# A change to a kernel

A Trainium2 kernel in raw Bass. Each change is traced through the code before it is run; then its result is given, and at the end why.

## The inputs

From the reference program:

~~~python
D_MODEL = 1024
BATCH = 1
SEQ = 512
DEPTH = 1
N_MEM = 256
D_MIX = D_MODEL
D_MLSTM = D_MIX // 2
N_MLSTM_HEADS = 4
MLSTM_HEAD_DIM = D_MLSTM // N_MLSTM_HEADS
MLSTM_CHUNK = 128
CONV_WIDTH = 5
D_GMLP = D_MIX - D_MLSTM
N_GMLP_GROUPS = 4
GMLP_GROUP_DIM = D_GMLP // N_GMLP_GROUPS
GMLP_CHUNK = 128
N_GATES = 4 * N_MLSTM_HEADS
PROJ_COLS = 4 * D_MLSTM + N_GATES + 2 * D_GMLP
N_XATTN_HEADS = 4
XATTN_HEAD_DIM = D_MODEL // N_XATTN_HEADS
N_EXPERT_GROUPS = 4
EXPERTS_PER_GROUP = 8
N_EXPERTS = N_EXPERT_GROUPS * EXPERTS_PER_GROUP
TOP_K_IN_GROUP = 2
D_EXPERT = D_MODEL // 2
MOE_BLOCK = 128
RMS_EPS = 1e-6
LN_EPS = 1e-5
NEG_INIT = -1e30
DEPTH_2 = 2
N_BRANCH = 4
BRANCH_WIDTH = 256
HEAD_DIM = 64
N_HEADS = BRANCH_WIDTH // HEAD_DIM
MLA_Q_RANK = 256
MLA_KV_RANK = 128
MLA_NOPE_DIM = 64
MLA_ROPE_DIM = 32
MLA_V_DIM = BRANCH_WIDTH // N_HEADS
ROPE_BASE = 10000.0
CONV_CH = BRANCH_WIDTH
CONV_WIDTH_2 = 31
FORGET_BIAS_INIT = 3.0
Q_BLOCK = 128
N_GROUPS = 4
TOP_K = 2
def setup_inputs(seed=0):
    out = dict(first_inputs(seed))
    for name, value in second_inputs(seed + 1).items():
        if name != "x":
            out[name + "_2"] = value
    return out
def setup_inputs(seed=0):
    import zlib
    import numpy as np
    out = dict(_drawn_inputs(seed))
    spreads = {}
    factors = {'conv_b': 4.621,
     'ln_v_b': 3.822,
     'b_rg': 3.634,
     'b_re': 4.284,
     'b_gate_2': 8.0,
     'b_forget_2': 64.0,
     'mla_q_norm_2': 8.0,
     'mla_kv_norm_2': 8.0,
     'conv_b_2': 5.443,
     'conv_ln_g_2': 8.0,
     'conv_ln_b_2': 7.07,
     'b_router_group_2': 6.294,
     'b_router_expert_2': 5.291}
    for name, (base, spread) in spreads.items():
        noise = np.random.default_rng([zlib.crc32(name.encode()), seed]).standard_normal(out[name].shape)
        drawn = base * np.exp(spread * noise) if base else spread * noise
        out[name] = jnp.asarray(drawn.astype(out[name].dtype))
    for name, factor in factors.items():
        out[name] = (out[name] * factor).astype(out[name].dtype)
    return out
~~~

## The kernel

This version passes the check below. Parts that the changes do not touch are left out, as marked.

~~~python
from contextlib import ExitStack
import numpy as np
import concourse.bass as bass
from concourse import mybir
from concourse.alu_op_type import AluOpType as ALU
P = 128
F32 = mybir.dt.float32
F32R = mybir.dt.float32r
HI, LO = 0, 1
I32 = mybir.dt.int32
U32 = mybir.dt.uint32
ACT = mybir.ActivationFunctionType
AX_X = mybir.AxisListType.X
BIG = 1e30
D = 1024
S = 512
DC = D // P
TT = S // P
NE = 32
NG = 4
EPG = NE // NG
SLOTS = 64
# ... lines 23 to 30 left out
    def sb(self, name, shape, dtype=F32, side=None):
        return self.stack.enter_context(self.nc.sbuf_tensor(f"{self.name}_{name}", shape, dtype, side=side))
    def sem(self, name):
        handle = self.nc.alloc_semaphore(f"{self.name}_{name}")
        self.sems.append(handle)
        return handle
# ... lines 37 to 44 left out
        self.engine, self.semaphore, self.count = engine, semaphore, 0
# ... lines 46 to 49 left out
def cols(ap, n):
    return ap.unsqueeze(len(ap.shape)).to_broadcast(list(ap.shape) + [n])
class Item:
    def __init__(self, chunk, operands, rows, n, engine, out):
        self.chunk, self.operands, self.rows, self.n, self.engine, self.out = chunk, operands, rows, n, engine, out
WIDTH = 256
FIRST = 4
def dense(nc, name, k, chunks, items, raw_ring=3, side=None, before=None, act_side=None, pe_side=None, banks=8,
          act_item=None, sp_side=None):
    ps = k["ps"]
# ... lines 60 to 62 left out
    nth, counts = [], {"act": 0, "dve": 0}
# ... lines 64 to 178 left out
def by_token(chunk, hT, t, a, b, engine, out, kc=DC):
    return Item(chunk, lambda w: [(hT[:, p, c, t * P:(t + 1) * P], w[:, q, c, a:b]) for c in range(kc) for p, q in PARTS],
                P, b - a, engine, out)
def by_feature(chunk, hT, a, engine, out, n=S, kc=DC):
    return Item(chunk, lambda w: [(w[:, p, c, a:a + P], hT[:, q, c, 0:n]) for c in range(kc) for p, q in PARTS],
                P, n, engine, out)
class TurnSplit:
    def __init__(self, nc, k, tiles, src, dst, n, factor=None, bias=None, spare=None):
        self.nc, self.k, self.tiles, self.src, self.dst, self.n, self.factor = nc, k, tiles, src, dst, n, factor
        self.bias, self.spare = bias, spare
# ... lines 189 to 193 left out
        return self.k["ps"][:, c, 0:self.tiles * P]
# ... lines 195 to 197 left out
                last = self.nc.tensor.transpose(self.bank(c)[:, t * P:(t + 1) * P], self.src(t, c), self.k["ident"][:])
            last.then_inc(self.full, 1)
    def high(self, act, c):
        act.wait_ge(self.full, c + 1)
        scale = 1.0 if self.factor is None else self.factor[:, c:c + 1]
        high = self.dst[:, HI, c, :]
        if self.bias is None:
            self.nc.scalar.activation(high, self.bank(c), ACT.Identity, scale=scale).then_inc(self.high_ready, 1)
# ... lines 206 to 210 left out
        bias = self.bias[:, c:c + 1]
        self.nc.scalar.activation(high, self.bank(c), ACT.Identity, scale=scale, bias=bias).then_inc(self.high_ready, 1)
        act.wait_ge(self.high_ready, c + 1)
        self.nc.scalar.activation(self.spare[:, c, :], high, ACT.Identity, scale=-1.0, bias=bias).then_inc(self.away_ready, 1)
    def low(self, dve, c):
        vec = self.nc.vector
# ... lines 217 to 236 left out
class Split:
# ... lines 238 to 243 left out
    def high(self, act, c):
        self.nc.scalar.activation(self.dst[:, HI, c, :], self.src[:, c, :], ACT.Identity,
                                  scale=self.factor).then_inc(self.high_ready, 1)
# ... lines 247 to 250 left out
def turn_split(nc, name, k, tiles, src, dst, n, factor=None):
    turned = TurnSplit(nc, k, tiles, src, dst, n, factor)
# ... lines 253 to 266 left out
def plain(nc, out, gain=None):
# ... lines 268 to 274 left out
def rms_rows(nc, name, parts, eps, loads=()):
    with Stage(nc, name) as st:
# ... lines 277 to 280 left out
        with nc.Block() as block:
# ... lines 282 to 288 left out
            def _(act):
# ... lines 290 to 293 left out
                act.sem_inc(squared, 1)
# ... lines 295 to 315 left out
        self.column, self.mask, self.row, self.shift, self.add = column, mask, row, shift, add
# ... lines 317 to 323 left out
def attention(nc, name, k, kind, units, query, key, value, out, dv, scale, branches=None):
    ps, ident, vec, sca = k["ps"], k["ident"], nc.vector, nc.scalar
    U = len(units)
    late = 1 if kind in ("stick", "mlstm") else 0
    with Stage(nc, name) as st:
# ... lines 329 to 342 left out
        t_full = st.sem("turned")
# ... lines 344 to 360 left out
        with nc.Block() as block:
# ... lines 362 to 400 left out
            def _(act):
# ... lines 402 to 404 left out
                for n in range(steps):
# ... lines 406 to 408 left out
                    if n < U:
# ... lines 410 to 412 left out
                        if kind in ("softmax", "decayed"):
                            wait(act, t_full, n - 1)
                            src = buf(lg, n) if u.mask is not None else scores(n)
                            sca.activation(buf(pr, n), src, ACT.Exp, bias=nm[:, n:n + 1],
                                           scale=scale if kind == "softmax" else 1.0,
# ... lines 418 to 422 left out
                        else:
# ... lines 424 to 426 left out
                            sca.activation(buf(tmp, n), buf(tmp, n), ACT.Ln, bias=1.0).then_inc(mid, 1)
# ... lines 428 to 433 left out
                    if kind != "stick" and 0 <= m < U:
# ... lines 435 to 437 left out
                        sca.activation(prT[:, m % 2, 0:w_], ps[:, 2 + m % 2, 0:w_], ACT.Identity).then_inc(wt_ready, 1)
# ... lines 439 to 544 left out
    vec, sca = nc.vector, nc.scalar
# ... lines 546 to 599 left out
class ExpertRing:
    def __init__(self, nc, st, w_gate_up, w_down, ff, early):
        self.st, self.w_gate_up, self.w_down, self.ff = st, w_gate_up, w_down, ff
# ... lines 603 to 605 left out
        order = [(s, m) for s in range(self.n) for m in range(2)]
        self.early, self.late = order[:early], order[early:]
    def place(self, parts):
        for s, m in parts:
            if m == 0:
                self.gu[s] = self.st.sb(f"gate_up{s}", [P, 2, DC, self.ff], side="right")
            else:
                self.wd[s] = self.st.sb(f"down{s}", [P, self.ff // P, D], side="right")
# ... lines 614 to 623 left out
    def back(self, j):
        per = 2 * DC * self.ff // (TT * D)
        flat = self.gu[j // per][:].rearrange("p m c f -> p (m c f)")
        a = j % per * TT * D
        return flat[:, a:a + TT * D].rearrange("p (t d) -> p t d", t=TT)
class Router:
# ... lines 630 to 635 stand in the diff
        self.gidxf = st.sb("gidxf", [P, TT, 1])
        self.emax = st.sb("emax", [P, TT, 8])
        self.eidxf = st.sb("eidxf", [P, TT, 2])
        self.hot = st.sb("hot", [P, 2, TT, NE])
        self.both = st.sb("both", [P, TT, NE])
# ... lines 641 to 647 stand in the diff
    TURNS, TAIL = NE // RING, NE % RING
    HALF = FF // 2
# ... lines 650 to 656 stand in the diff
        xT = st.sb("xT", [P, DC, SLOTS])
        at_blk = xT[:].rearrange("p c s -> p (c s)")[:, 0:2 * TT * TABLE].rearrange("p (j t b) -> p j t b", j=2, t=TT)
        arena = st.sb("arena", [P, 2, D])
        landing, gathered = arena[0:SLOTS], arena[SLOTS:P, 0]
        if finish is not None:
            finish_rows = st.sb("finish_rows", [P, 2, D])
            finish_landed = st.sem("finish_landed")
        hot, both, gpad, gmax, emax = router.hot, router.both, router.gpad, router.gmax, router.emax
        silu = st.sb("silu", [P, 2, HALF])
        hid = st.sb("hid", [P, 2, HALF])
        hidT = st.sb("hidT", [P, NF, SLOTS])
# ... lines 668 to 671 left out
        nblk = st.sb("nblk", [P, 3, NE])
        ends = st.sb("ends", [P, 3, NE])
        slot = st.sb("slot", [P, TT, NE])
        picked = st.sb("picked", [P, 2, TT, NE])
# ... lines 676 to 679 left out
        table = st.sb("table", [1, 2, NE], I32)
        pair_table = st.sb("pair_table", [1, 1], I32)
        part = st.sb("part", [P, 4, TABLE])
        tokcol = st.sb("tokcol", [SLOTS, TABLE], U32)
        choicecol = st.sb("choicecol", [P, TABLE], U32)
        choicecur = [st.sb(f"choicecur{n}", [P, 1], U32) for n in range(2)]
        tokcur = [st.sb(f"tokcur{n}", [SLOTS, 1], U32) for n in range(2)]
# ... lines 687 to 690 left out
        table_ready = st.sem("table_ready")
        hot_slots_ready = st.sem("hot_slots_ready")
        tokT_ready = st.sem("tokT_ready")
        tokcol_ready = st.sem("tokcol_ready")
# ... lines 695 to 700 stand in the diff
        turned = st.sem("turned")
        xT_scaled = st.sem("xT_scaled")
        xT_ready = st.sem("xT_ready")
# ... lines 704 to 716 left out
        if norm.out is not None:
            norm_rows = ring.gu[2][:].rearrange("p m c f -> p (m c f)")[:, 0:2 * D].rearrange("p (n d) -> p n d", n=2)
            norm_rows_landed, finished, out_stored = (st.sem(n) for n in ("norm_rows_landed", "finished", "out_stored"))
        ps_turn = ps[:, 0, :]
        ps_gu = [ps[:, 1 + q, 0:HALF] for q in range(2)]
        ps_hid = [ps[:, 3 + q, 0:HF * SLOTS] for q in range(2)]
        ps_y = ps[:, 5, :]
        ps_tok = ps[:, 6, 0:TABLE]
        def blocks_of(eng, e):
            return eng.value_load(table[0:1, 0, bass.ds(e, 1)], min_val=1, max_val=S // SLOTS)
        def pairs_of_blocks(eng):
            return eng.value_load(pair_table[0:1, 0:1], min_val=1, max_val=MAX_BLOCKS // 2)
        with nc.Block() as block:
            @block.sync
            def _(sp):
                if finish is not None:
                    for n in range(2):
                        sp.dma_start(finish_rows[:, n], finish[n].partition_broadcast(P)).then_inc(finish_landed, 16)
                ring.load_first(sp, ring.late)
                sp.wait_ge(table_ready, 2)
# ... lines 737 to 751 left out
                for t in range(TT):
                    for j in range(2):
                        a = 2 * S * j + 2 * P * t
                        sp.dma_start(ring.back(j)[:, t, :], y_dram[a:a + 2 * P].rearrange("(p h) d -> p (h d)", p=P)
                                     ).then_inc(back_landed[j * TT + t], 16)
                    if norm.out is not None and t == 0:
                        for n in range(2):
                            sp.dma_start(norm_rows[:, n], norm.rows[n].partition_broadcast(P)).then_inc(norm_rows_landed, 16)
                if norm.out is not None:
                    for t in range(TT):
                        sp.wait_ge(finished, t + 1)
                        sp.dma_start(norm.out[t * P:(t + 1) * P], x[:, t, :]).then_inc(out_stored, 16)
                    sp.wait_ge(out_stored, 16 * TT)
            @block.tensor
            def _(pe):
                pe.wait_ge(hot_slots_ready, 1)
                for j in range(2):
                    for t in range(TT):
                        for q in range(2):
# ... lines 771 to 777 stand in the diff
                    for c in range(1, DC):
                        last = nc.tensor.transpose(ps_turn[:, c * SLOTS:(c + 1) * SLOTS], gathered[:, c * P:(c + 1) * P],
                                                   here)
                    last.then_inc(turned, 1)
                def turn_hid(g, q):
                    pe.wait_ge(hid_ready, g * 2 + (q + 1))
                    for f in range(HF):
                        last = nc.tensor.matmul(ps_hid[q][:, f * SLOTS:(f + 1) * SLOTS],
# ... lines 786 to 793 stand in the diff
                    pe.wait_ge(ring.landed[s][0], (turn_ + 1) * 16)
                    with pe.Fori(0, blocks_of(pe, turn_ * RING + s)):
                        g = pe.snap(done)
                        pe.wait_ge(xT_ready, g + 1)
                        for q in range(2):
                            span = slice(q * HALF, (q + 1) * HALF)
                            for c in range(DC):
                                nc.tensor.matmul(ps_gu[q][0:SLOTS], xT[:, c, :], ring.gu[s][:, 0, c, span],
                                                 start=c == 0, stop=c == DC - 1)
                                last = nc.tensor.matmul(ps_gu[q][SLOTS:P], xT[:, c, :], ring.gu[s][:, 1, c, span],
# ... lines 804 to 806 left out
                        pe.wait_ge(rows_staged, g + 2)
                        turn()
                        turn_hid(g, 1)
                        pe.wait_ge(ring.landed[s][1], (turn_ + 1) * 16)
                        pe.wait_ge(y_copied, g + 1)
                        for f in range(NF):
                            if f % HF == 0:
                                pe.wait_ge(hidT_ready, g * 2 + (f // HF + 1))
                            for h in range(2):
                                last = nc.tensor.matmul(ps_y[h * SLOTS:(h + 1) * SLOTS], hidT[:, f, :],
                                                        ring.wd[s][:, f, h * 512:(h + 1) * 512],
# ... lines 818 to 821 left out
                    for s in range(RING):
                        expert(turn_, s)
                for s in range(TAIL):
# ... lines 825 to 830 stand in the diff
                done = act.alloc_register(f"{name}_done")
                act.reg_mov(done, 0)
                with act.Fori(0, NE) as e:
                    with act.Fori(0, blocks_of(act, e)):
                        g = act.snap(done)
                        for q in range(2):
                            act.wait_ge(gu_ready, g * 2 + (q + 1))
                            nc.scalar.activation(silu[SLOTS:P, q], ps_gu[q][0:SLOTS], ACT.Silu).then_inc(silu_ready, 1)
# ... lines 839 to 844 left out
                sca.activation(added[:, 5, 0:1], k["ones"][:, 0:1], ACT.Sqrt)
                junk = ring.back(1)
                def square(t):
                    act.wait_ge(centred, t + 1)
                    sca.activation(junk[:, t, :], x[:, t, :], ACT.Square,
                                   bias=added[:, 1, t:t + 1] if norm.centre else 0.0,
                                   accum_out=added[:, 2, t:t + 1]).then_inc(squared, 1)
                def rescale(t):
                    act.wait_ge(factors_ready, t + 1)
                    if norm.centre:
                        sca.activation(x[:, t, :], x[:, t, :], ACT.Identity, scale=added[:, 4, t:t + 1],
                                       bias=added[:, 5, t:t + 1]).then_inc(normed, 1)
                    else:
                        sca.activation(x[:, t, :], x[:, t, :], ACT.Identity, scale=added[:, 4, t:t + 1]).then_inc(normed, 1)
# ... lines 859 to 866 left out
            def _(dve):
                link = Chain(dve, chain)
                vec = nc.vector
                def rounded(out, src, scale, shift, least=0.0):
                    link(vec.tensor_scalar(out[0], src, scale, shift, ALU.mult, ALU.add))
                    link(vec.tensor_scalar(out[1], out[0], ROUND, None, ALU.add))
                    link(vec.tensor_scalar(out[2], out[1], -ROUND, least, ALU.add, ALU.max))
                    return out[2]
                dve.sem_inc(y_copied, 1)
                vec.tensor_tensor(diff[:, 0:TT * NG].rearrange("p (t g) -> p t g", t=TT), gpad[:, :, 0:NG],
# ... lines 877 to 883 stand in the diff
                link(vec.tensor_tensor(slot[:], ps[:, 7, 0:TT * NE].rearrange("p (t e) -> p t e", e=NE),
                                       ends[:, 2:3].to_broadcast([P, TT, NE]), ALU.add))
                for j in range(2):
                    link(vec.tensor_tensor(picked[:, j], slot[:], hot[:, j], ALU.mult))
                link(vec.tensor_reduce(slotf[:], picked[:].rearrange("p j t e -> p (j t) e"), AX_X, ALU.add))
                in_block = rounded([blk[:, n] for n in range(3)], slotf[:], 1.0 / SLOTS, 0.5 / SLOTS - 0.5)
                link(vec.scalar_tensor_tensor(pos[:], in_block, -float(SLOTS), slotf[:], ALU.mult, ALU.add))
                vec.tensor_tensor(at_pos.rearrange("p j t s -> p (j t) s"),
                                  k["iota"][:, 0:SLOTS].unsqueeze(1).to_broadcast([P, 2 * TT, SLOTS]),
                                  pos[:].unsqueeze(2).to_broadcast([P, 2 * TT, SLOTS]), ALU.is_equal)
                flat = at_blk.rearrange("p j t b -> p (j t) b")
                link(vec.tensor_tensor(flat, k["iota"][:, 0:TABLE].unsqueeze(1).to_broadcast([P, 2 * TT, TABLE]),
# ... lines 896 to 901 stand in the diff
                vec.tensor_copy(pair_table[:], n_pairs).then_inc(table_ready, 1)
                dve.wait_ge(tokT_ready, 1)
                vec.tensor_scalar(part[:, 0], ps_tok, 1.0, float(4 * S + 2), ALU.is_lt, ALU.mult)
                link(vec.tensor_scalar(part[:, 1], ps_tok, float(S), float(-S), ALU.is_gt, ALU.mult))
                link(vec.scalar_tensor_tensor(part[:, 3], ps_tok, -1.0, part[:, 1], ALU.add, ALU.add))
                vec.tensor_tensor(tokcol[:], part[0:SLOTS, 3], part[0:SLOTS, 0], ALU.add).then_inc(tokcol_ready, 1)
# ... lines 908 to 910 left out
                link(vec.tensor_reduce(gsum[:], expd[:, 0:TT * NG].rearrange("p (t g) -> p t g", t=TT), AX_X, ALU.add))
                link(vec.scalar_tensor_tensor(gsum[:], expd[:, TT * NG:], 1.0, gsum[:], ALU.add, ALU.mult))
# ... lines 913 to 922 stand in the diff
                    first = vec.tensor_tensor(xT[:], view, cols(gain, SLOTS), ALU.mult)
                    if bias is None:
                        first.then_inc(xT_ready, 1)
                    else:
# ... lines 927 to 935 stand in the diff
                dve.reg_mov(done, 0)
                with dve.Fori(0, NE) as e:
                    with dve.Fori(0, blocks_of(dve, e)):
                        g = dve.snap(done)
                        for q in range(2):
                            dve.wait_ge(silu_ready, g * 2 + (q + 1))
                            vec.tensor_tensor(hid[SLOTS:P, q], silu[SLOTS:P, q], ps_gu[q][SLOTS:P], ALU.mult).then_inc(hid_ready, 1)
# ... lines 943 to 948 left out
                        dve.wait_ge(rows_gathered[0], (g + 4) // 2 * 16)
                        dve.wait_ge(rows_gathered[1], (g + 3) // 2 * 16)
                        vec.tensor_scalar(gathered[:], landing[:, bass.ds(g % 2, 1)].rearrange("p one d -> p (one d)"),
                                          1.0, None, ALU.mult).then_inc(rows_staged, 1)
# ... lines 953 to 957 left out
                dve.sem_inc(y_copied, 1)
                def add(t, j):
# ... lines 960 to 962 left out
                    form = (x[:, t, :], ring.back(j)[:, t, :], weight[:, j, t:t + 1], x[:, t, :], ALU.mult, ALU.add)
                    if not j:
                        vec.scalar_tensor_tensor(*form).then_inc(back_used, 1)
                    elif norm.centre:
                        link(vec.scalar_tensor_tensor(*form, accum_out=added[:, 0, t:t + 1]))
                        vec.tensor_scalar(added[:, 1, t:t + 1], added[:, 0, t:t + 1], -1.0 / D, None, ALU.mult).then_inc(centred, 1)
                    else:
                        vec.scalar_tensor_tensor(*form).then_inc(centred, 1)
                def mean(t):
                    dve.wait_ge(squared, t + 1)
                    vec.tensor_scalar(added[:, 3, t:t + 1], added[:, 2, t:t + 1], 1.0 / D, norm.eps, ALU.mult, ALU.add
                                      ).then_inc(mean_ready, 1)
                def factors(t):
                    at = slice(t, t + 1)
                    dve.wait_ge(root_ready, t + 1)
                    if norm.centre:
# ... lines 979 to 982 left out
                def last_factors(t):
                    if norm.out is not None:
                        dve.wait_ge(normed, t + 1)
                        if t == 0:
                            dve.wait_ge(norm_rows_landed, 32)
# ... lines 988 to 993 stand in the diff
                add(0, 0)
                add(0, 1)
# ... lines 996 to 1006 left out
            def _(pool):
                def step_aside():
                    nc.gpsimd.tensor_tensor(aside[:], ident[0:1, 0:1], ident[0:1, 0:1], ALU.mult)
                def gather(n, p):
                    nc.gpsimd.tensor_copy(tokcur[p][:], tokcol[:, bass.ds(n, 1)]).then_inc(tokcur_ready, 1)
                    pool.wait_ge(tokcur_ready, n + 1)
                    step_aside()
                    nc.gpsimd.indirect_dma_start(landing[:, p], None, rows_dram, bass.IndirectOffsetOnAxis(tokcur[p][:], 0),
                                                 bounds_check=S - 1, oob_is_err=False).then_inc(rows_gathered[p], 16)
                def store(n, p):
                    nc.gpsimd.tensor_copy(choicecur[p][:], choicecol[:, bass.ds(n, 1)]).then_inc(choicecur_ready, 1)
                    pool.wait_ge(choicecur_ready, n + 1)
# ... lines 1019 to 1034 stand in the diff
                    for p in range(2):
                        n = pair * 2 + p
                        pool.wait_ge(rows_staged, n + 2)
                        gather(n + 3, 1 - p)
                        pool.wait_ge(y_copied, n + 2)
                        store(n, p)
                for n in range(2):
                    pool.wait_ge(rows_gathered[n], n_pairs * 16 + 32 - 16 * n)
# ... lines 1043 to 1052 left out
COLS = Columns([("g_mix", 8), ("g_xattn", 8), ("g_mem", 8), ("g_moe", 8), ("conv_w", 40), ("conv_b", 8), ("b_s", 4)]
               + [("g_final", 8), ("ln2_g0", 8), ("ln2_b0", 8)]
               + [(f"{n}{l}", w) for l in range(2) for n, w in (("b_gate", 32), ("q_norm", 2), ("kv_norm", 1), ("conv_w2", 62),
                                                               ("conv_b2", 2), ("ln_g2", 2), ("ln_b2", 2),
                                                               ("ln1_g", 8), ("ln1_b", 8))])
ROWS_ = Columns([("gate_b", 16), ("g_head", 512), ("ln_v_g", 512), ("ln_v_b", 512), ("g_final", 1024), ("inv_freq", 16)]
                + [(f"{n}{l}", w) for l in range(2) for n, w in (("b_forget", 4), ("ln1_g", 1024), ("ln1_b", 1024),
                                                                ("ln2_g", 1024), ("ln2_b", 1024))])
def running_log_sigmoid(nc, name, k, f, nf, after_from, b):
    ps = k["ps"]
    with Stage(nc, name) as st:
# ... lines 1064 to 1070 left out
        with nc.Block() as block:
            @block.scalar
            def _(act):
# ... lines 1074 to 1077 left out
                nc.scalar.activation(l1[:], e[:], ACT.Ln, bias=1.0).then_inc(ln_ready, 1)
# ... lines 1079 to 1091 left out
                    last = nc.tensor.matmul(forward[:, u:TT], k["ones"][:], ls[:, 0:TT - u, 0:after_from],
                                            start=False, stop=u == TT - 1)
                if after_from < nf:
                    nc.tensor.matmul(backward, k["after"][:], ls[:, :, after_from:nf], start=True, stop=False)
                    for u in range(1, TT):
                        last = nc.tensor.matmul(backward[:, 0:TT - u], k["ones"][:], ls[:, u:TT, after_from:nf],
                                                start=False, stop=u == TT - 1)
                last.then_inc(summed, 1)
def spread_rows(nc, name, k, r, n, rows):
    ps = k["ps"]
# ... lines 1102 to 1122 left out
def mixer_one(nc, k, x, col, i):
    ps, vec, sca = k["ps"], nc.vector, nc.scalar
    H, DH = 4, P
    with Stage(nc, "mix") as sx:
# ... lines 1127 to 1131 left out
        with Stage(nc, "mixa") as sa:
# ... lines 1133 to 1257 left out
            def by_act(act, c):
# ... lines 1259 to 1263 left out
                if c == 7:
# ... lines 1265 to 1269 left out
                    sca.activation(l1[:], e_[:], ACT.Ln, bias=1.0).then_inc(ln_ready, 1)
# ... lines 1271 to 1278 left out
                        nc.tensor.matmul(forward[:, u:TT], k["ones"][:], ls[:, 0:TT - u, 0:4], start=False, stop=u == TT - 1)
                    nc.tensor.matmul(backward, k["after"][:], ls[:, :, 4:8], start=True, stop=False)
                    for u in range(1, TT):
                        last = nc.tensor.matmul(backward[:, 0:TT - u], k["ones"][:], ls[:, u:TT, 4:8], start=False,
                                                stop=u == TT - 1)
# ... lines 1284 to 1319 left out
            with Stage(nc, "mixg") as st:
# ... lines 1321 to 1324 left out
                with nc.Block() as block:
                    @block.scalar
                    def _(act):
# ... lines 1328 to 1331 left out
                        for t in range(TT):
# ... lines 1333 to 1336 left out
                            act.sem_inc(squared, 1)
# ... lines 1338 to 1358 left out
def project_onto(nc, name, k, hT, w, x, alpha, before):
    chunks = [chunk_of(w, a, a + WIDTH) for a in range(0, D, WIDTH)]
    items = []
    for c in range(D // WIDTH):
        for t in range(TT):
            xs = x[:, t, c * WIDTH:(c + 1) * WIDTH]
            items.append(by_token(c, hT, t, 0, WIDTH, "dve", lambda eng, src, xs=xs: eng.scalar_tensor_tensor(
                xs, xs, alpha, src, ALU.mult, ALU.add)))
    dense(nc, name, k, chunks, items, before=before)
def project_route(nc, name, k, hT, w_dram, x, alpha, before, router, ring, eps, rows, turned_rows, gain, bias=None,
                  store=None, raw_ring=3, residual=None, first=None):
    ps, vec, sca = k["ps"], nc.vector, nc.scalar
    chunks = [chunk_of(w_dram, a, a + WIDTH) for a in range(0, D, WIDTH)]
# ... lines 1372 to 1374 left out
    with Stage(nc, name) as st:
        raw = st.sb("raw", [P, RAW, DC, WIDTH])
        w = st.sb("w", [P, 2, 2, DC, WIDTH], F32R)
# ... lines 1378 to 1384 stand in the diff
        first_high_ready, first_low_ready = st.sem("first_high_ready"), st.sem("first_low_ready")
        (router_landed, high_ready, low_ready, bank_full, summed, chain, mean_ready, root_ready, factors_ready, normed,
         turned, out_by_act, out_by_dve, routed, logits_read, hot_ready, ranked) = (st.sem(n) for n in (
             "router_landed", "high_ready", "low_ready", "bank_full", "summed", "dve_chain", "mean_ready", "root_ready",
             "factors_ready", "normed", "turned", "out_by_act", "out_by_dve", "routed", "logits_read", "hot_ready", "ranked"))
# ... lines 1390 to 1393 left out
        def wait_low(engine, c):
            if c == 0:
                engine.wait_ge(first_low_ready, FIRST)
# ... lines 1397 to 1403 stand in the diff
            def _(sp):
                def load(c):
                    sp.dma_start(raw_of(c), chunks[c]).then_inc(landed[(c - skip) % RAW], 16)
                for c in range(skip, RAW + skip):
                    load(c)
                for dst, src in router.loads:
# ... lines 1410 to 1417 left out
                ring.load_first(sp, ring.early)
# ... lines 1419 to 1424 left out
            def _(pe):
# ... lines 1426 to 1441 left out
                def turn_rows(t):
# ... lines 1443 to 1446 left out
                    for c in range(DC):
                        last = nc.tensor.transpose(ps[:, 2 * (t % 2) + c // 4, c % 4 * P:(c % 4 + 1) * P],
                                                   rows(t)[:, c * P:(c + 1) * P], k["ident"][:])
                    last.then_inc(turned, 1)
                def route(t):
                    if t == 0:
                        pe.wait_ge(router_landed, 16 * len(router.loads))
# ... lines 1454 to 1457 left out
                    for c in range(DC):
                        last = nc.tensor.matmul(logits(t), turned_rows[:, t % 2, c, :], router.w[:, c, :],
                                                start=c == 0, stop=c == DC - 1)
# ... lines 1461 to 1472 stand in the diff
                        project(c, t)
                for t in range(TT - 1):
# ... lines 1475 to 1484 left out
            def _(act):
# ... lines 1486 to 1495 left out
                def norm(t):
# ... lines 1497 to 1499 left out
                    if bias is None and t >= 2:
                        act.wait_ge(turned, t - 1)
                        act.wait_ge(stored[t % 2], 16)
                    if bias is None:
                        sca.activation(rows(t), x[:, t, :], ACT.Identity, scale=r[:, 2, t:t + 1]).then_inc(normed, 1)
                    else:
                        sca.activation(rows(t), x[:, t, :], ACT.Identity, scale=r[:, 2, t:t + 1],
                                       bias=r[:, 3, t:t + 1]).then_inc(normed, 1)
                def out(t):
                    act.wait_ge(turned, t + 1)
                    if t >= 2:
                        act.wait_ge(routed, t - 1)
                    for c in range(DC // 2):
# ... lines 1513 to 1515 left out
                        else:
                            last = sca.activation(turned_rows[:, t % 2, c, :], src, ACT.Identity, scale=gain[:, c:c + 1],
                                                  bias=bias[:, c:c + 1])
# ... lines 1519 to 1532 left out
            def _(dve):
# ... lines 1534 to 1542 left out
                def add(c, t):
# ... lines 1544 to 1551 left out
                    vec.scalar_tensor_tensor(xs, xs, alpha, ps[:, i % 8, 0:WIDTH], ALU.mult, ALU.add).then_inc(summed, 1)
# ... lines 1553 to 1569 left out
                def out(t):
                    dve.wait_ge(turned, t + 1)
# ... lines 1572 to 1581 left out
                def choose(t):
# ... lines 1583 to 1588 left out
                    dve.sem_inc(logits_read, 1)
# ... lines 1590 to 1600 left out
                    vec.tensor_tensor(both[:, t], router.hot[:, 0, t], router.hot[:, 1, t], ALU.add).then_inc(hot_ready, 1)
# ... lines 1602 to 1670 left out
        vec, k, ang = self.nc.vector, self.k, self.ang
# ... lines 1672 to 1676 left out
        link = Chain(dve, self.chain)
# ... lines 1678 to 1692 left out
def token_mixer(nc, name, k, x, col, i, l, router, ring, rows_dram, norm):
    ps, vec, sca = k["ps"], nc.vector, nc.scalar
    alpha = (2.0 * 2) ** 0.25
    H = 4
    with Stage(nc, name) as sx:
# ... lines 1698 to 1702 left out
        with Stage(nc, name + "a") as sa:
# ... lines 1704 to 1711 left out
            with Stage(nc, name + "v") as sc:
# ... lines 1713 to 1850 left out
                silu = cg
# ... lines 1852 to 1888 left out
                def by_act(act, n, emptied):
# ... lines 1890 to 1895 left out
                    if n == 11:
                        act.sem_inc(squared, 1)
# ... lines 1898 to 1900 left out
                    if n == 16:
                        act.wait_ge(za_turned, 1)
                        for c in range(3):
                            gain = col(f"q_norm{l}")[:, c:c + 1] if c < 2 else col(f"kv_norm{l}")
# ... lines 1905 to 1919 left out
                    if n == 26:
                        for c in range(2):
                            act.wait_ge(ys_turned, c + 1)
                            sca.activation(silu[:, c, :], mla_bank(c), ACT.Silu, scale=col(f"ln_g2{l}")[:, c:c + 1],
                                           bias=col(f"ln_b2{l}")[:, c:c + 1]).then_inc(silu_ready, 1)
                        act.wait_ge(silu_ready, 2)
                        sca.copy(yT[:, HI], silu[:]).then_inc(high_ready, 1)
# ... lines 1927 to 1948 left out
                                    last = nc.tensor.transpose(ps[0:96, j, t * P:(t + 1) * P], src[:, t, j % H, :], k["ident"][:])
# ... lines 1950 to 1992 left out
class GatedBranches:
# ... lines 1994 to 2017 left out
    def load(self, sp, u):
# ... lines 2019 to 2022 left out
        sp.dma_start(self.raw[:, slot, 0:DC], self.w_gates[:, :, b * D + a:b * D + a + P]).then_inc(self.landed[slot], 16)
# ... lines 2024 to 2031 left out
        ps, nc = self.k["ps"], self.nc
# ... lines 2033 to 2068 left out
    def act_steps(self, act, pieces):
        until = (pieces + 1) // 3
        for u in range(self.next["act"], until):
# ... lines 2072 to 2076 left out
            if u in self.by_log:
# ... lines 2078 to 2082 left out
                sca.activation(sg, sg, ACT.Exp, scale=-1.0).then_inc(self.gate_ready, 1)
            else:
                sca.activation(sg, z, ACT.Tanh, scale=0.5, bias=self.half_b[:, g:g + 1]).then_inc(self.gate_ready, 1)
# ... lines 2086 to 2088 left out
        vec = self.nc.vector
        def link(instruction):
            self.chained += 1
            instruction.then_inc(self.dve_chain, 1)
            dve.wait_ge(self.dve_chain, self.chained)
# ... lines 2094 to 2109 left out
    def finish(self, next_raw, next_dram, next_landed):
# ... lines 2111 to 2129 left out
def program(nc, i, out, dump=None):
    with ExitStack() as ctx:
        ps = ctx.enter_context(nc.psum_tensor("ps", [P, 8, 512], F32))
        with Stage(nc, "all") as st:
# ... lines 2134 to 2142 left out
            col = lambda n: columns[:, COLS.at[n][0]:COLS.at[n][1]]
# ... lines 2144 to 2151 left out
            with Stage(nc, "m1") as s1:
                w_sT = s1.sb("w_sT", [P, 4, P])
                k["mask_ge"] = s1.sb("mask_ge", [P, 2 * S - P])
                k["after"] = s1.sb("after", [P, P])
# ... lines 2156 to 2160 left out
                k["start_up"] = lambda h: start_up(nc, k, x, i["x"][0], h, columns, i["columns"], loads, col)
                k["w_sT"], k["ln_v"] = w_sT, ln_v
                k["rows"]["g_head"] = g_head[:]
                mixer_one(nc, k, x, col, i)
            dump and dump("mix", x)
            with Stage(nc, "m3") as s3:
                router = Router(s3, i["w_rg"][0], i["b_rg"][0], i["w_re"][0], i["b_re"][0])
                rows_dram = nc.dram_tensor("e0_dram_rows", [S, D], F32).ap()
                ring = ExpertRing(nc, s3, i["w_gate_up"][0], i["w_down"][0], 512, 3)
                cross_attention(nc, k, x, col, i, router, ring, rows_dram)
# ... lines 2171 to 2177 stand in the diff
                    router = Router(sr, i["w_router_group_2"][l], i["b_router_group_2"][l], i["w_router_expert_2"][l],
                                    i["b_router_expert_2"][l])
                    rows_dram = nc.dram_tensor(f"e{l + 1}_dram_rows", [S, D], F32).ap()
                    ring = ExpertRing(nc, sr, i["w_exp_gate_up_2"][l], i["w_exp_down_2"][l], 256, 5)
                    token_mixer(nc, f"t{l}", k, x, col, i, l, router, ring, rows_dram, norm)
                    dump and dump(f"tm{l}", x)
# ... lines 2184 to 2190 stand in the diff
    def cols_(v):
        return v.reshape(-1, P).T
    parts = {"g_mix": cols_(inputs["g_mix"]), "g_xattn": cols_(inputs["g_xattn"]), "g_mem": cols_(inputs["g_mem"]),
             "g_moe": cols_(inputs["g_moe"]), "conv_w": cols_(inputs["conv_w"]), "conv_b": cols_(inputs["conv_b"]),
             "b_s": inputs["b_s"][0].T, "g_final": cols_(inputs["g_final"]), "ln2_g0": cols_(inputs["ln2_g_2"][0]),
             "ln2_b0": cols_(inputs["ln2_b_2"][0])}
    for l in range(2):
        for n, src in (("b_gate", "b_gate_2"), ("q_norm", "mla_q_norm_2"), ("kv_norm", "mla_kv_norm_2"),
                       ("conv_w2", "conv_w_2"), ("conv_b2", "conv_b_2"), ("ln_g2", "conv_ln_g_2"), ("ln_b2", "conv_ln_b_2"),
                       ("ln1_g", "ln1_g_2"), ("ln1_b", "ln1_b_2")):
            parts[f"{n}{l}"] = cols_(inputs[src][l])
    return np.ascontiguousarray(np.concatenate([parts[n] for n in COLS.at], axis=1))
def rows_of(inputs):
# ... lines 2204 to 2206 left out
    for l in range(2):
        for n, src in (("b_forget", "b_forget_2"), ("ln1_g", "ln1_g_2"), ("ln1_b", "ln1_b_2"), ("ln2_g", "ln2_g_2"),
# ... lines 2209 to 2241 left out
~~~

## The check

Each version is built for the chip and then run in the instruction-level simulator with its race detector on. The run must end, and the outputs must be finite and agree with the reference within bounds. A version can fail by a data race, a semaphore race, a deadlock, NaN or inf, wrong values, a read of memory that it has not written, or a refusal by the build. The simulator fills memory that was never written with NaN and refuses most reads of bytes that still belong to an earlier tile.

## Change 1, to the kernel above

~~~diff
--- before.py
+++ after.py
@@ -630,6 +630,7 @@
     def __init__(self, st, w_rg, b_rg, w_re, b_re):
         self.w = st.sb("router", [P, DC, NG + NE])
         self.bias = st.sb("router_bias", [P, NG + NE])
+        self.r = st.sb("r", [P, 5, TT])
         self.gpad = st.sb("gpad", [P, TT, 8])
         self.gmax = st.sb("gmax", [P, TT, 8])
         self.gidx = st.sb("gidx", [P, TT, 8], U32)
@@ -641,7 +642,7 @@
         self.loads = [(self.w[:, :, 0:NG], w_rg.rearrange("(c p) n -> p c n", p=P)),
                       (self.w[:, :, NG:], w_re.rearrange("(c p) n -> p c n", p=P)),
                       (self.bias[:, 0:NG], b_rg.partition_broadcast(P)), (self.bias[:, NG:], b_re.partition_broadcast(P))]
-def moe(nc, name, k, x, rows_dram, gain, bias, ring, router, norm, alpha=1.0, finish=None):
+def moe(nc, name, k, x, rows_dram, scaled, gain, bias, ring, router, norm, alpha=1.0, finish=None):
     FF = ring.ff
     NF = FF // P
     RING = ring.n
@@ -650,7 +651,7 @@
     HF = HALF // P
     ident, ps = k["ident"], k["ps"]
     y_dram = nc.dram_tensor(f"{name}_dram_y", [4 * S, D // 2], F32).ap()
-    spare_dram = nc.dram_tensor(f"{name}_dram_spare", [4, SLOTS], F32).ap()
+    spare_dram = nc.dram_tensor(f"{name}_dram_spare", [5, SLOTS], F32).ap()
     with Stage(nc, name) as st:
         y = st.sb("y", [P, 2, D // 2])
         at_pos = y[:, 0].rearrange("p (j t s) -> p j t s", j=2, t=TT)
@@ -695,6 +696,10 @@
         choicecol_ready = st.sem("choicecol_ready")
         tokcur_ready = st.sem("tokcur_ready")
         choicecur_ready = st.sem("choicecur_ready")
+        near = st.sb("near", [P, 2 * TT])
+        near_pos = y[:, 1].rearrange("p (n s) -> p n s", s=SLOTS)
+        first_pos = silu[:].rearrange("p q f -> p (q f)")[:, 0:TT * SLOTS].rearrange("p (t s) -> p t s", t=TT)
+        first_pos_ready = st.sem("first_pos_ready")
         rows_gathered = [st.sem(f"rows_gathered{n}") for n in range(2)]
         landing_cleared = st.sem("landing_cleared")
         rows_staged = st.sem("rows_staged")
@@ -771,7 +776,6 @@
                             last = nc.tensor.matmul(ps_tok[q * SLOTS:(q + 1) * SLOTS], at_pos[:, j, t, :], at_blk[:, j, t, :],
                                                     start=j + t == 0, stop=j + t == TT)
                 last.then_inc(tokT_ready, 1)
-                pe.wait_ge(table_ready, 2)
                 def turn():
                     here = ident[SLOTS:P, SLOTS:P]
                     nc.tensor.matmul(ps_turn[:, 0:SLOTS], gathered[:, 0:P], here, start=True, stop=True)
@@ -786,8 +790,15 @@
                                                 hid[SLOTS:P, q, f * P:(f + 1) * P], ident[SLOTS:P, SLOTS:P],
                                                 start=True, stop=True)
                     last.then_inc(hid_turned, 1)
-                pe.wait_ge(rows_staged, 1)
-                turn()
+                def first_rows():
+                    pe.wait_ge(first_pos_ready, 1)
+                    for c in range(DC):
+                        for t in range(TT):
+                            last = nc.tensor.matmul(ps_turn[:, c * SLOTS:(c + 1) * SLOTS], x[:, t, c * P:(c + 1) * P],
+                                                    first_pos[:, t, :], start=t == 0, stop=t == TT - 1)
+                    last.then_inc(turned, 1)
+                first_rows()
+                pe.wait_ge(table_ready, 2)
                 done = pe.alloc_register(f"{name}_done")
                 pe.reg_mov(done, 0)
                 def expert(turn_, s):
@@ -825,6 +836,8 @@
                     expert(TURNS, s)
             @block.scalar
             def _(act):
+                nc.scalar.activation(landing[:].rearrange("p n d -> p (n d)"), k["ones"][0:SLOTS, 0:1].to_broadcast([SLOTS, 2 * D]),
+                                     ACT.Identity, scale=0.0).then_inc(landing_cleared, 1)
                 act.wait_ge(diff_ready, 1)
                 nc.scalar.activation(expd[:], diff[:], ACT.Exp).then_inc(exp_ready, 1)
                 act.wait_ge(table_ready, 2)
@@ -877,7 +890,7 @@
                                   gmax[:, :, 0:1].to_broadcast([P, TT, NG]), ALU.subtract)
                 link(vec.tensor_tensor(diff[:, TT * NG:], emax[:, :, 1], emax[:, :, 0], ALU.subtract))
                 vec.tensor_copy(gpad[:, 0, 0:1], diff[:, 0:1]).then_inc(diff_ready, 1)
-                blocks = rounded([nblk[:, n] for n in range(3)], ps[:, 6, 0:NE], 1.0 / SLOTS, 0.5 - 0.5 / SLOTS, 1.0)
+                blocks = rounded([nblk[:, n] for n in range(3)], ps[:, 7, TT * NE:(TT + 1) * NE], 1.0 / SLOTS, 0.5 - 0.5 / SLOTS, 1.0)
                 link(vec.tensor_tensor_scan(ends[:, 0], blocks, blocks, 0.0, ALU.add, ALU.bypass))
                 link(vec.tensor_tensor(ends[:, 1], ends[:, 0], blocks, ALU.subtract))
                 link(vec.tensor_scalar(ends[:, 2], ends[:, 1], float(SLOTS), None, ALU.mult))
@@ -896,6 +909,13 @@
                                        in_block.unsqueeze(2).to_broadcast([P, 2 * TT, TABLE]), ALU.is_equal))
                 vec.tensor_tensor(flat, flat, k["choice"][:].rearrange("p j t -> p (j t)").unsqueeze(2).to_broadcast(
                     [P, 2 * TT, TABLE]), ALU.mult).then_inc(hot_slots_ready, 1)
+                link(vec.tensor_scalar(near[:], in_block, 0.0, None, ALU.is_equal))
+                if not scaled:
+                    for j in range(2):
+                        last = vec.tensor_tensor(near[:, j * TT:(j + 1) * TT], near[:, j * TT:(j + 1) * TT], router.r[:, 2], ALU.mult)
+                    link(last)
+                link(vec.tensor_tensor(near_pos, at_pos.rearrange("p j t s -> p (j t) s"), cols(near[:], SLOTS), ALU.mult))
+                vec.tensor_tensor(first_pos, near_pos[:, 0:TT], near_pos[:, TT:], ALU.add).then_inc(first_pos_ready, 1)
                 vec.tensor_copy(table[0:1, 0], blocks[0:1]).then_inc(table_ready, 1)
                 vec.tensor_copy(table[0:1, 1], ends[0:1, 0])
                 n_pairs = rounded([pairs[:, n] for n in range(3)], ends[0:1, 0, NE - 1:NE], 0.5, 0.25)
@@ -913,10 +933,8 @@
                 link(vec.reciprocal(weight[:, 0], gsum[:]))
                 link(vec.tensor_tensor(weight[:, 1], weight[:, 0], expd[:, TT * NG:], ALU.mult))
                 if alpha != 1.0:
-                    dve.wait_ge(finish_landed, 32)
-                    for t in range(TT):
-                        last = vec.scalar_tensor_tensor(x[:, t, :], x[:, t, :], alpha, finish_rows[:, 0], ALU.mult, ALU.mult)
-                    link(last)
+                    def grow(t):
+                        return vec.scalar_tensor_tensor(x[:, t, :], x[:, t, :], alpha, finish_rows[:, 0], ALU.mult, ALU.mult)
                 def turn_copy(n):
                     dve.wait_ge(turned, n)
                     view = ps_turn.rearrange("p (c s) -> p c s", c=DC)
@@ -927,9 +945,13 @@
                         first.then_inc(xT_scaled, 1)
                         dve.wait_ge(xT_scaled, n)
                         vec.tensor_tensor(xT[:], xT[:], cols(bias, SLOTS), ALU.add).then_inc(xT_ready, 1)
-                dve.wait_ge(rows_gathered[0], 16)
-                vec.tensor_copy(gathered[:], landing[:, 0]).then_inc(rows_staged, 1)
+                dve.sem_inc(rows_staged, 1)
                 turn_copy(1)
+                if finish is not None:
+                    dve.wait_ge(finish_landed, 32)
+                    for t in range(2):
+                        last = grow(t)
+                    link(last)
                 dve.wait_ge(rows_gathered[1], 16)
                 vec.tensor_copy(gathered[:], landing[:, 1]).then_inc(rows_staged, 1)
                 done = dve.alloc_register(f"{name}_done")
@@ -988,6 +1010,9 @@
                         link(vec.tensor_tensor(x[:, t, :], x[:, t, :], norm_rows[:, 0], ALU.mult))
                         vec.tensor_tensor(x[:, t, :], x[:, t, :], norm_rows[:, 1], ALU.add).then_inc(finished, 1)
                 if finish is not None:
+                    for t in range(2, TT):
+                        last = grow(t)
+                    link(last)
                     for t in range(TT):
                         last = vec.scalar_tensor_tensor(x[:, t, :], finish_rows[:, 1], alpha, x[:, t, :], ALU.mult, ALU.add)
                     link(last)
@@ -1019,16 +1044,15 @@
                     step_aside()
                     nc.gpsimd.indirect_dma_start(y_dram, bass.IndirectOffsetOnAxis(choicecur[p][:], 0), y[:, p], None,
                                                  bounds_check=4 * S - 1, oob_is_err=False).then_inc(y_stored[p], 16)
-                nc.gpsimd.memset(landing[:], 0.0).then_inc(landing_cleared, 1)
                 pool.wait_ge(landing_cleared, 1)
                 pool.wait_ge(tokcol_ready, 1)
-                for n in range(2):
-                    gather(n, n)
+                pool.sem_inc(tokcur_ready, 1)
+                gather(1, 1)
+                gather(2, 0)
+                nc.gpsimd.dma_start(spare_dram[4:5], ident[0:1, 0:SLOTS]).then_inc(rows_gathered[0], 16)
                 for n in range(4):
                     nc.gpsimd.dma_start(spare_dram[n:n + 1], ident[0:1, 0:SLOTS]).then_inc(y_stored[n % 2], 16)
                 pool.wait_ge(choicecol_ready, 1)
-                pool.wait_ge(rows_staged, 1)
-                gather(2, 0)
                 pool.wait_ge(table_ready, 2)
                 n_pairs = pairs_of_blocks(pool)
                 with pool.Fori(0, n_pairs) as pair:
@@ -1378,7 +1402,7 @@
         ring.place(ring.early)
         stats = st.sb("stats", [P, TT, n_chunks, vec.BN_STATS_DIM])
         mv = st.sb("mv", [P, TT, vec.BN_AGGR_DIM])
-        r = st.sb("r", [P, 5, TT])
+        r = router.r
         landed = [st.sem(f"weights_landed{n}") for n in range(RAW)]
         skip = 0 if first is None else 1
         raw_of = lambda c: raw[:, (c - skip) % RAW] if c >= skip else first[0]
@@ -1397,7 +1421,7 @@
             else:
                 engine.wait_ge(low_ready, c)
         logits = lambda t: ps[:, 4 + t % 2, 0:NG + NE]
-        counts, rank = ps[:, 6, 0:NE], ps[:, 7, 0:TT * NE].rearrange("p (t e) -> p t e", e=NE)
+        rank = ps[:, 7, 0:(TT + 1) * NE].rearrange("p (t e) -> p t e", e=NE)
         both = router.both
         with nc.Block() as block:
             @block.sync
@@ -1461,12 +1485,9 @@
                     last.then_inc(routed, 1)
                 def count(t):
                     pe.wait_ge(hot_ready, t + 1)
-                    nc.tensor.matmul(counts, k["ones"][:], both[:, t, :], start=t == 0, stop=t == TT - 1)
-                    last = nc.tensor.matmul(rank[:, t, :], k["before"][:], both[:, t, :], start=t == 0, stop=t == TT - 1)
-                    if t + 1 < TT:
-                        last = nc.tensor.matmul(rank[:, t + 1:TT, :], k["ones"][:],
-                                                both[:, t:t + 1, :].to_broadcast([P, TT - 1 - t, NE]), start=False, stop=False)
-                    last.then_inc(ranked, 1)
+                    nc.tensor.matmul(rank[:, t, :], k["before"][:], both[:, t, :], start=t == 0, stop=False)
+                    nc.tensor.matmul(rank[:, t + 1:TT + 1, :], k["ones"][:], both[:, t:t + 1, :].to_broadcast([P, TT - t, NE]),
+                                     start=False, stop=t == TT - 1).then_inc(ranked, 1)
                 before.pe(pe)
                 for c in range(n_chunks - 1):
                     for t in range(TT):
@@ -2171,7 +2192,7 @@
                 dump and dump("xa", x)
                 ring.place(ring.late)
                 norm = Norm(False, 1e-6, (col("g_final"),), (gain_row("g_final"),))
-                moe(nc, "e0", k, x, rows_dram, col("g_moe"), None, ring, router, norm)
+                moe(nc, "e0", k, x, rows_dram, False, col("g_moe"), None, ring, router, norm)
             dump and dump("first", x)
             for l in range(2):
                 with Stage(nc, f"r{l}") as sr:
@@ -2184,7 +2205,7 @@
                     ring.place(ring.late)
                     norm = Norm(True, 1e-5, () if l else (col("ln2_g0"), col("ln2_b0")),
                                 (gain_row(f"ln2_g{l}"), gain_row(f"ln2_b{l}")), out[0] if l else None)
-                    moe(nc, f"e{l + 1}", k, x, rows_dram, col(f"ln1_g{l}"), col(f"ln1_b{l}"), ring, router, norm,
+                    moe(nc, f"e{l + 1}", k, x, rows_dram, True, col(f"ln1_g{l}"), col(f"ln1_b{l}"), ring, router, norm,
                         (2.0 * 2) ** 0.25, (gain_row(f"ln1_g{l}"), gain_row(f"ln1_b{l}")))
                 dump and dump(f"ln{l}2", x)
 def columns_of(inputs):
~~~

### Trace

1. The hunks, in order.
 - Router: `self.r = st.sb("r", [P, 5, TT])` is new, 80 bytes per partition.
 - `moe` takes a new parameter `scaled`.
 - `spare_dram` grows from 4 rows to 5.
 - New `near`, `near_pos` in `y[:, 1]`, `first_pos` in `silu`, and semaphore `first_pos_ready`.
 - PE: the `table_ready` wait moves down; `first_rows` replaces the first `turn()` and writes bank 0.
 - ACT clears `landing` and increments `landing_cleared`.
 - DVE reads counts from bank 7, columns 128:160, instead of bank 6.
 - DVE builds `near`, `near_pos`, `first_pos`.
 - DVE: `grow` is split; `sem_inc(rows_staged)` replaces the first staging copy.
 - Pool: the memset and `gather(0, 0)` go; `tokcur_ready` gets a bare increment; a spare DMA raises `rows_gathered[0]`.
 - `project_route`: `r = router.r`; `rank` has TT+1 slices; `count` has two matmuls.
 - Two call sites pass `scaled`.

2. `r` and names. `r` is written during `project_route` and read in `moe`. Does it live long enough? The Router is built on `s3` or `sr`, which enclose both calls, and `r = router.r` makes the old writes land there. The index matches: `scale=r[:, 2, t:t+1]` is the row scale. Space grows by 80 bytes moved outward and 32 bytes for `near`; the total cannot be formed.

3. Counts in bank 7. Trip t=0: `rank[:, 0]` with start=True clears the bank's bits and writes columns 0:32. The second matmul, start=False, writes columns 32:160, whose bits are clear, so it overwrites. t=1: columns 32:64 accumulate `before`, 64:160 accumulate `ones`. t=3: 96:128 accumulate, and `rank[:, 4:5]` with a `[P, 1, 32]` operand takes the fourth addend. Column group 4 is therefore the sum over all four t, the old `counts`. Is a missing stop on the rank slices harmful? By the Trainium skill's page "PSUM — Partial Sum Buffer", the stop flag has no effect on the chip, and before the change slices 0 to 2 were likewise finished by t=3 without a stop of their own. `ranked` increments on the second matmul, and matmuls complete in order. Columns 128:160 lie inside the `0:WIDTH` region that projections use, in the bank `rank` already occupied, so the new columns bring no other bank into contact. Bank 6 loses a writer.

4. Readers of bank 7 in `moe`. DVE reads `ps[:, 7, 128:160]`, shape [P, 32], as `nblk[:, n]` is. PE in this stage writes banks 0 to 6 by the printed views, so no PE write meets that read.

5. `near`. `in_block` is [P, 8] by its `unsqueeze(2).to_broadcast([P, 2 * TT, TABLE])`. For slots 0 to 63 the rounded argument runs from about -0.492 to 0.492, giving 0, and max with 0.0 holds it there; `is_equal` to 0.0 gives 1. Every expert has at least one block, so global block 0 is expert 0's first block. A token selects expert 0 at most once, so the sum over j has at most one non-zero per token and slot. Is the read order held? `link` closes `near`, then two in-place multiplies run on disjoint halves and `link(last)` waits for the later one; DVE is strict FIFO and the second's completion follows the first's. `near_pos` is linked before `first_pos` reads it. `at_pos` was finished before the linked op on `flat`.

6. Sizes of aliases. `y[:, 1]` has 512 columns = 8*64. `silu` flat has 2*HALF: 512 for FF=512, 256 for FF=256; `first_pos` needs 4*64 = 256, an exact fit in the second case. Does ACT overwrite `silu` while PE reads it? ACT waits `gu_ready` 1, which PE raises after `first_rows` in its own order. `y[:, 1]`: the first y result needs PE products made after `xT_ready` 1, which DVE raises after `near_pos` was consumed. Both close.

7. `first_rows`. Operands: `x[:, t, c*128:(c+1)*128]` is K=128 tokens by M=128 features; `first_pos[:, t, :]` is 128 by 64. Output is `ps_turn[:, 64c:64c+64]`, features by slots, the layout `turn_copy` views. For each c, t=0 starts and t=3 stops before c+1 begins, so a later start clears bits of finished groups only. c=7 ends at column 512, one bank. All operands are fp32.

8. Values of x. For e0, `scaled` False: `rows(t)` is x times `r[:, 2]`, and `near` carries that factor while x stays the residual. For e1 and e2, `scaled` True: is x already normalised? The definition of `rows` for that call is left out, but `grow` multiplies x by `alpha` and `finish_rows[:, 0]` (ln1_g), and the end adds `finish_rows[:, 1]`, which needs x to hold the normalised row without gain. So unscaled one-hot selection is right, and `turn_copy` applies gain and bias. Empty slots become 0, as the cleared landing gave.

9. `grow` against PE. Does DVE alter x while PE reads it? `turn_copy(1)` begins with `dve.wait_ge(turned, n)`; `turned` 1 is on the last matmul of `first_rows`. `grow(0)`, `grow(1)` follow that. `grow(2)`, `grow(3)` come after the expert loops, and `link(last)` precedes the addition of `finish_rows[:, 1]`. Each t grows once. `finish_landed` 32 is waited before the first. With `finish` None no `grow` is called.

10. xT and bank 0. `at_blk` lives in xT; `turned` 1 also follows PE's `ps_tok` matmuls, so the xT write is ordered. The next `turn()` waits `rows_staged` 2, raised after DVE read `ps_turn` for block 0 in order.

11. ACT clear. Output is [64, 2048] fp32 in SBUF, input a step-0 read of `ones`, times 0.0, giving 0. Pool waits `landing_cleared` 1 before any gather; DVE sees it through the gather's completion. The second half is read after `rows_gathered[1]` 16.

12. Pool counts. `tokcur_ready`: bare increment 1, gather(1) makes 2 and waits 2, gather(2) makes 3 and waits 3. Can the bare increment satisfy a wait without the copy? No: 2 needs both. `rows_staged`: bare 1, block 1 copy makes 2; PE's g=0 waits 2, Pool's n=0 waits 2 before gather(3, 1), which reuses `landing[:, 1]` just staged.

13. `rows_gathered[0]`: gather(2) and the spare DMA are in flight together, each 16. The Trainium skill's "DMA: Bandwidth & Descriptors" warns that two in-flight DMAs sharing a semaphore can satisfy a partial wait. Which waits exist? The 16 wait was removed. DVE at g=0 waits (0+4)//2*16 = 32, the full sum; g=1 also 32; g=2 waits 48. gather(4, 0) is issued only after `rows_staged` 3, which DVE raises past the wait for 32, so it cannot fill that count. Semaphore 1: g=0 waits 16 (gather 1), g=1 waits 32 (gather 3), and gather(3) follows `rows_staged` 2, after the 16 wait. Final: 16*n_pairs + 32 and 16*n_pairs + 16 match the issued totals.

14. Reuse of `landing[:, 0]` by gather(2) without a `rows_staged` wait: nothing reads half 0 for block 0 any more. `tokcur[0]` is first written there. `spare_dram[4:5]` is inside the 5 rows and unshared.

15. Deadlock check. DVE raises `hot_slots_ready`, `first_pos_ready`, `table_ready` with no wait on PE between them; PE raises `tokT_ready` before waiting for `first_pos_ready`. The chain has no cycle, and `table_ready` is still waited before `blocks_of`.

16. Weighing. The riskiest new access is the shared `rows_gathered[0]` with two DMAs outstanding, closed by DVE's first wait being 32 and gather(4) being behind it. Next is PE reading x beside `grow`, closed by `turned`. What remains is the unprinted space total and the left-out `rows` binding, supported by `grow`. No failure was followed to its end; the forecast is a pass.

Verdict before the run: it passes the check (chance of passing: 87 in 100).

### Result

The version passed the check. It also gave the right result on a Trainium2 chip.

## Why change 1 passed

A near version failed with a data race:

~~~text
RaceCondition: Single-core race (core 0)
WRITE(e0_dram_spare) without proper synchronization with prior op WRITE(e0_dram_spare) that updates e0_rows_gathered0 to 32, but this WRITE only waited on e0_rows_gathered0 >= 0 since its last clear or decrement (180 increments before that are not counted). Both are SDMA packets (numbered per (queue, engine) ring, over the whole run, in the order their producers registered them): prior is packets on SWDGE queue 0 (qPoolDynamic) engines 0,1,2,3,4,5,6,7,8,9,10,11,12,13,14,15 (#2 on engine 0); current is packets on SWDGE queue 0 (qPoolDynamic) engines 0,1,2,3,4,5,6,7,8,9,10,11,12,13,14,15 (#3 on  [cut]
[cut]
~~~

From that version to this one:

~~~diff
--- before.py
+++ after.py
@@ -652,5 +652,5 @@
     ident, ps = k["ident"], k["ps"]
     y_dram = nc.dram_tensor(f"{name}_dram_y", [4 * S, D // 2], F32).ap()
-    spare_dram = nc.dram_tensor(f"{name}_dram_spare", [4, SLOTS], F32).ap()
+    spare_dram = nc.dram_tensor(f"{name}_dram_spare", [5, SLOTS], F32).ap()
     with Stage(nc, name) as st:
         y = st.sb("y", [P, 2, D // 2])
@@ -1050,5 +1050,5 @@
                 gather(1, 1)
                 gather(2, 0)
-                nc.gpsimd.dma_start(spare_dram[0:1], ident[0:1, 0:SLOTS]).then_inc(rows_gathered[0], 16)
+                nc.gpsimd.dma_start(spare_dram[4:5], ident[0:1, 0:SLOTS]).then_inc(rows_gathered[0], 16)
                 for n in range(4):
                     nc.gpsimd.dma_start(spare_dram[n:n + 1], ident[0:1, 0:SLOTS]).then_inc(y_stored[n % 2], 16)
~~~

The spare DMA only pads `rows_gathered[0]`, making up for the dropped `gather(0, 0)`, so DVE's first wait of 32 can be met. The easy break is its destination. Right after it, `for n in range(4)` writes `spare_dram[n:n + 1]`, and Pool waits on nothing between these DMAs.

The near version sent the padding DMA to `spare_dram[0:1]`, the row of trip n=0. The message reports two writes to `e0_dram_spare`: the prior one brings `e0_rows_gathered0` to 32, and the current one has waited only on 0. They are packets #2 and #3 on engine 0. After `gather(1, 1)` and `gather(2, 0)` as #0 and #1, these are likely the padding DMA and trip n=0.

The rule is in the Trainium skill's "DMA: Bandwidth & Descriptors", and the message applies it to these two writes: one queue or engine does not order a DMA behind an earlier DMA's write of the same bytes; a wait on the earlier one's completion semaphore does.

Here `spare_dram[4:5]`, with the tensor enlarged to `[5, SLOTS]`, overlaps none of rows 0 to 3, so no order is needed. In the near version both writes carry the same `ident` bytes and no printed line reads the spare, so harm on a chip is unlikely (not run).

The trace in hindsight. The forecast was right. Step 14 decided it: "inside the 5 rows and unshared" is exactly what separates the two versions, though it is one clause without the loop's rows 0 to 3 beside it. Step 16 named another risk first, the shared `rows_gathered[0]`. Its recount holds: g=0 and g=1 wait 32, g=2 waits 48, and `gather(4, 0)` follows `rows_staged` 3, which comes after the 32 wait. The totals also match: 16*n_pairs + 32 and 16*n_pairs + 16. Steps 2 and 8 rested on an unformed space total and the left-out `rows` binding; the build and the right values settle both.

To carry over. When a change adds a dummy DMA only to raise a semaphore, compare its destination bytes with those of every other DMA in flight beside it, since one queue does not order their writes.
